# A change to a kernel

A Trainium2 kernel in Tile. Each change is traced through the code before it is run; then its result is given, and at the end why.

## The inputs

From the reference program:

~~~python
D_MODEL = 1024
BATCH = 1
SEQ = 256
DEPTH = 2
HEAD_DIM_ATTN = 64
N_HEADS_SB = 8
N_HEADS_DIL = 8
WIDTH_SB = N_HEADS_SB * HEAD_DIM_ATTN
WIDTH_DIL = N_HEADS_DIL * HEAD_DIM_ATTN
ATTN_WIDTH = WIDTH_SB + WIDTH_DIL
DIL_CONFIGS = ((128, 1), (512, 4), (2048, 16))
Q_BLOCK = 128
NUM_BUCKETS = 32
MAX_DISTANCE = 2048
N_HEADS_MLSTM = 8
HEAD_DIM_MLSTM = D_MODEL // N_HEADS_MLSTM
MLSTM_WIDTH = N_HEADS_MLSTM * HEAD_DIM_MLSTM
MLSTM_CHUNK = 128
CONV_WIDTH = 4
FORGET_BIAS_LO = 3.0
FORGET_BIAS_HI = 6.0
D_FF = 2816
N_EVEN = (DEPTH + 1) // 2
N_ODD = DEPTH // 2
EPS = 1e-6
N_EVEN_2 = (DEPTH + 1) // 2
N_ODD_2 = DEPTH // 2
HEAD_DIM = 64
NEG = -1e30
BIG = 1e30
NORM_EPS = 1e-6
N_BUCKETS = 32
MAX_DISTANCE_2 = 1024
N_BIAS_HEADS = 8
NSA_HEADS = 8
NSA_KV_HEADS = 2
NSA_GROUP = NSA_HEADS // NSA_KV_HEADS
CMP_LEN = 32
CMP_STRIDE = 16
CMP_HIDDEN = 256
SLC_BLOCK = 64
SLC_TOPN = 16
NSA_WINDOW = 512
NSA_QBLOCK = 128
MOBA_HEADS = 8
MOBA_BLOCK = 256
MOBA_TOPK = 3
MLA_HEADS = 4
def setup_inputs(seed=0):
    out = dict(first_inputs(seed))
    for name, value in second_inputs(seed + 1).items():
        if name != "x":
            out[name + "_2"] = value
    return out
def setup_inputs(seed=0):
    import zlib
    import numpy as np
    out = dict(_drawn_inputs(seed))
    spreads = {}
    factors = {'mlstm_head_g': 3.473,
     'rel_table_2': 3.129,
     'final_norm_2': 8.362,
     'norm_mix_2': 8.0,
     'norm_ffn_2': 3.498,
     'nsa_pos_k_2': 8.0,
     'nsa_pos_v_2': 8.0,
     'nsa_ck_w1_2': 4.53,
     'nsa_ck_w2_2': 5.074,
     'mla_q_norm_2': 8.0,
     'mla_kv_norm_2': 8.0,
     'mla_w_q_up_2': 3.111,
     'swa_sinks_2': 46.57}
    for name, (base, spread) in spreads.items():
        noise = np.random.default_rng([zlib.crc32(name.encode()), seed]).standard_normal(out[name].shape)
        drawn = base * np.exp(spread * noise) if base else spread * noise
        out[name] = jnp.asarray(drawn.astype(out[name].dtype))
    for name, factor in factors.items():
        out[name] = (out[name] * factor).astype(out[name].dtype)
    return out
~~~

## The kernel

This version passes the check below. Parts that the changes do not touch are left out, as marked.

~~~python
import math
from contextlib import ExitStack
import numpy as np
import concourse.bass as bass
import concourse.tile as tile
from concourse import mybir
import concourse._compat as _compat
def _warn_once_fixed(msg, *args, **kwargs):
    kwargs.pop("level", None)
_compat.warn_once_per_call_stack = _warn_once_fixed
# ... lines 11 to 16 stand in the diff
PSUM = bass.MemoryType.PSUM
T = 256
D = 1024
K = 8
FF = 2816
EPS = 1e-6
NEG = -1e30
def _bucket(dist, max_distance):
    d = np.maximum(dist, 1).astype(np.float32)
    lg = np.log((d / np.float32(16)).astype(np.float32)).astype(np.float32)
    lg = (lg / np.float32(math.log(max_distance / 16)) * np.float32(16)).astype(np.float32)
    return np.where(dist < 16, np.maximum(dist, 0), np.minimum(16 + lg.astype(np.int32), 31))
def _constants():
    c = {}
    i = np.arange(128)
    r, q = i[:, None], i[None, :]
    f = np.float32
# ... lines 34 to 40 stand in the diff
    c["c_sq"] = sq
    u = np.arange(384)
    delta = 255 - u
    oh = np.zeros((32, 2, 384), f)
    add = np.zeros((8, 2, 384), f)
    for j, md in enumerate((2048, 1024)):
        b = _bucket(np.maximum(delta, 0), md)
        oh[b, j, u] = 1.0
        oh[:, j, delta < 0] = 0.0
    cnt = ((delta <= 128).astype(int) + (delta % 4 == 0) + (delta % 16 == 0))
    with np.errstate(divide="ignore"):
        add[:, 0] = np.where((delta < 0) | (cnt == 0), NEG, np.log(np.maximum(cnt, 1)))
    add[:, 1] = np.where(delta < 0, NEG, 0.0)
    c["c_oh"] = oh
    c["c_add"] = add
    z = np.zeros((128, 256), f)
    z[np.arange(256)[None, :] > 128 + i[:, None]] = NEG
    c["c_causal"] = z
    rep = np.zeros((128, 128 + 8), f)
# ... lines 60 to 64 left out
    lc = np.zeros((128, 2, 2, 32), f)
    for j, win in enumerate((512, 128)):
        b = _bucket(np.arange(win), 1024)
        for o, q in enumerate((1, 0)):
            for p in range(128):
                n = np.bincount(b[q * 128 + p + 1:], minlength=32)
                with np.errstate(divide="ignore"):
                    lc[p, j, o] = np.where(n > 0, np.log(np.maximum(n, 1)), NEG)
    c["c_lc"] = lc
    inv = (10000.0 ** (-(np.arange(0, 64, 2, dtype=np.float32)) / np.float32(64))).astype(f)
    ang = (np.arange(T, dtype=f)[:, None] * inv[None, :]).astype(f).T
    rope = np.zeros((64, 2, T), f)
# ... lines 77 to 85 stand in the diff
    def __init__(self, ctx, tc, A):
        self.tc, self.nc, self.A, self.ctx = tc, tc.nc, A, ctx
        self.NR, self.NS = 5, 3
        self.const = ctx.enter_context(tc.tile_pool(name="const", bufs=1))
        self.raw = ctx.enter_context(tc.tile_pool(name="raw", bufs=self.NR))
        self.spl = ctx.enter_context(tc.tile_pool(name="spl", bufs=self.NS))
        self.wk = ctx.enter_context(tc.tile_pool(name="wk", bufs=1))
        self.psum = ctx.enter_context(tc.tile_pool(name="psum", bufs=1, space=PSUM))
# ... lines 94 to 98 left out
        self.srt = None
# ... lines 100 to 104 left out
    def pump(self, defer=False):
        nc = self.nc
        if self.late:
            nc.vector.tensor_tensor(*self.late, OP.subtract)
            self.late = None
        while True:
            moved = False
            if self.n_load < len(self.queue) and self.n_load - self.n_split < self.NR:
                src, a, b = self.queue[self.n_load]
                t = self.raw.tile([128, a, b], FT, name="raw", tag="raw")
                nc.sync.dma_start(t, src)
                self.raws[self.n_load] = t
                self.n_load += 1
                moved = True
            if self.n_split < self.n_load and self.n_split - self.n_used < self.NS:
                src, a, b = self.queue[self.n_split]
                t = self.raws.pop(self.n_split)
                hi = self.spl.tile([128, a, b], FR, name="whi", tag="whi")
                lo = self.spl.tile([128, a, b], FR, name="wlo", tag="wlo")
                self.spls[self.n_split] = (hi, lo)
                self.n_split += 1
                moved = True
                if defer:
                    nc.scalar.activation(hi, t, AF.Copy)
                    self.late = lo, t, hi.bitcast(FT)
                    return
                self.split(hi, lo, t)
            if not moved:
                return
    def get(self, i=0, pump=True):
        if pump or self.late and self.n_split - 1 <= self.n_used + i:
            self.pump()
        return self.spls[self.n_used + i]
    def used(self, pump=True, defer=False):
        self.spls.pop(self.n_used)
        self.n_used += 1
        if pump:
            self.pump(defer)
    def split(self, hi, lo, x):
        self.nc.scalar.activation(hi, x, AF.Copy)
        self.nc.vector.tensor_tensor(lo, x, hi.bitcast(FT), OP.subtract)
    def mm3(self, out, w, wi, x, xi, start, stop):
        mm = self.nc.tensor.matmul
        (wh, wl), (xh, xl) = w, x
        mm(out, wh[wi], xh[xi], start=start, stop=False, skip_group_check=True)
        mm(out, wh[wi], xl[xi], start=False, stop=False, skip_group_check=True)
        mm(out, wl[wi], xh[xi], start=False, stop=stop, skip_group_check=True)
    def mm3s(self, todo, k):
        mm = self.nc.tensor.matmul
        for low in range(2):
            for out, (wh, wl), wi, (xh, xl), first in todo:
                if low:
                    mm(out, wh[:, k, wi], xl[:, k, :], start=False, stop=(k == K - 1), skip_group_check=True)
                else:
                    mm(out, wh[:, k, wi], xh[:, k, :], start=(first and k == 0), stop=False, skip_group_check=True)
                    mm(out, wl[:, k, wi], xh[:, k, :], start=False, stop=False, skip_group_check=True)
    def mm(self, out, w, x, start=True, stop=True):
        self.nc.tensor.matmul(out, w, x, start=start, stop=stop, skip_group_check=True)
    def bank(self, name="pw"):
        return self.psum.tile([128, 512], FT, name=name, tag="w", bufs=4)
    def abank(self, i, name="pa"):
        return self.psum.tile([128, 512], FT, name=name, tag=f"a{i}", bufs=1)
    def acc(self):
        return [self.abank(i, "pacc") for i in range(4)]
    def small(self, name, shape, src):
        t = self.const.tile(shape, FT, name=name)
        self.nc.gpsimd.dma_start(t, src)
        return t
    def bcast_rows(self, src, dims):
        return bass.AP(tensor=src.tensor, offset=src.offset, ap=[[0, 128]] + dims)
    def setup(self):
        nc, A, c = self.nc, self.A, self.const
# ... lines 177 to 181 left out
        ones = c.tile([128, 128], FT, name="ones")
        nc.gpsimd.memset(ones, 1.0)
        self.ones = ones
# ... lines 185 to 188 left out
        ident = c.tile([128, 128], FT, name="ident")
        nc.gpsimd.affine_select(out=ident, in_=ones, pattern=[[1, 128]], compare_op=OP.is_equal, fill=0.0, base=0,
                                channel_multiplier=-1)
        self.ident = ident
        self.x = self.wk.tile([128, K, T], FT, name="x", tag="x")
        nc.scalar.preload_act_table_set("silu_and_others")
        self.free_b = False
        return xin
    def setup_gains(self):
        nc, c = self.nc, self.const
        p = self.bank("pgain")
        nc.tensor.transpose(p[:, 0:96], self.grow, self.ident[0:96, 0:96])
# ... lines 201 to 204 left out
    def setup_late(self):
        nc, A, c = self.nc, self.A, self.const
        rows = {}
        for i, names in enumerate((("ada_b_2", "norm_mix_2", "norm_ffn_2"),
# ... lines 209 to 212 left out
            for name in names:
                v = A[name]
                m = int(np.prod(v.shape)) // 128
                nc.gpsimd.dma_start(t[n:n + m, :], bass.AP(tensor=v.tensor, offset=v.offset, ap=[[128, m], [1, 128]]))
                rows[name] = (i, n, m)
                n += m
            rows[i] = (t, n)
        csq = c.tile([128, 4, 128], FT, name="csq")
        nc.gpsimd.dma_start(csq, A["c_sq"][:, 0:4, :])
# ... lines 222 to 228 stand in the diff
        self.cw2 = c.tile([128, 2, 2, 64], FT, name="cw2")
        for i, n2 in enumerate(("nsa_ck_w2_2", "nsa_cv_w2_2")):
            nc.gpsimd.dma_start(self.cw2[:, i], A[n2][0].rearrange("(k p) d -> p k d", p=128))
# ... lines 232 to 238 stand in the diff
        for i in range(2):
            t, n = rows[i]
            p = self.bank("pprow")
            nc.tensor.transpose(p[:, 0:n], t[0:n, :], self.ident[0:n, 0:n])
# ... lines 243 to 246 left out
        self.cr = c.tile([128, 3, 128], FR, name="csr")
        nc.gpsimd.tensor_copy(self.cr[:, 0, :], self.ident)
# ... lines 249 to 253 left out
        self.gfin = cols("final_norm_2")
        self.cw = cols("mlstm_conv_w").rearrange("p (j m) -> p j m", j=4)
        self.hg = cols("mlstm_head_g")
        self.gq, self.gkv = cols("mla_q_norm_2"), cols("mla_kv_norm_2")
# ... lines 258 to 265 stand in the diff
        gain = self.nxt[0] == "gain"
        if gain:
            self.xh = self.wk.tile([128, K, T], FR, name="xnh")
            self.xl = self.wk.tile([128, K, T], FR, name="xnl")
            self.xn = (self.xh, self.xl)
        def copy(q):
            p = self.abank(q)
            for b in range(2):
                for k in range(2):
                    kk = 2 * q + k
                    nc.tensor.transpose(p[:, k * 256 + b * 128: k * 256 + b * 128 + 128],
                                        xin[:, b, kk * 128:(kk + 1) * 128], self.ident)
# ... lines 278 to 280 left out
            if gain:
                for k in range(2):
                    g = self.g[:, self.nxt[1], 2 * q + k:2 * q + k + 1]
                    nc.scalar.activation(self.xh[:, 2 * q + k, :], p[:, k * 256:(k + 1) * 256], AF.Copy, scale=g)
# ... lines 285 to 295 left out
        self.pump(True)
        for q in (2, 3):
            copy(q)
        self.pump(True)
        self.warm(9)
        for q in (2, 3):
            self.pre_low(q)
        self.pump()
        for q in range(4):
            self.square(self.x[:, 2 * q:2 * q + 2, :], q == 0, q == 3, nc.vector)
    def prepare(self):
        nc, A = self.nc, self.A
        self.strips = {}
        for j, table in ((0, A["rel_bias"]), (1, A["rel_table_2"])):
# ... lines 310 to 329 left out
            for q in range(4):
                p = self.bank("pstrip")
                self.mm(p, self.flip, f[:, 2 * q:2 * q + 2, :])
                nc.scalar.activation(s[:, 2 * q:2 * q + 2, :], p.rearrange("p (h j) -> p h j", h=2), AF.Copy)
            for i in ((0,), (1, 2))[j]:
                if i == 2:
                    nc.gpsimd.affine_select(out=s, in_=s, pattern=[[0, 8], [1, 256]], compare_op=OP.is_gt, fill=NEG,
# ... lines 337 to 341 left out
        nc, A, ap = self.nc, self.A, self.ph
# ... lines 343 to 380 left out
    def rsqrt(self, u, shape):
# ... lines 382 to 385 left out
        stt, tt = nc.vector.scalar_tensor_tensor, nc.vector.tensor_tensor
# ... lines 387 to 390 left out
        stt(t, t, 25.244674682617188, a, op0=OP.add, op1=OP.mult)
        stt(t, t, -42.85636520385742, a, op0=OP.add, op1=OP.mult)
        stt(y, t, 49.0879020690918, y, op0=OP.add, op1=OP.mult)
        return y
    def square(self, src, first, last, eng=None):
        tt = (eng or self.nc.gpsimd).tensor_tensor
# ... lines 397 to 400 left out
        sq = self.wk.tile([128, 512], FT, name="sq", bufs=2)
# ... lines 402 to 406 left out
    def r_cols(self, ps, n=D, s=None):
        v = self.wk.tile([128, 2], FT, name="st_v", bufs=2)
        self.col_sums(ps, self.sums if s is None else s, col=self.ones[:, 0:1])
# ... lines 410 to 414 left out
    def col_sums(self, ps, s, first=True, last=True, col=None):
# ... lines 416 to 419 left out
    def eps_cols(self, ps, v=None):
# ... lines 421 to 425 left out
    def r_rows(self, ps, y, name="rB"):
# ... lines 427 to 429 left out
    def pre_pair(self, q):
# ... lines 431 to 453 left out
        sq = wk.tile([128, 512], FT, name="sq", bufs=2)
# ... lines 455 to 467 left out
    def pre_sums(self, q):
# ... lines 469 to 471 left out
        sq = self.sqs.pop(q)
# ... lines 473 to 485 left out
    def pre_end(self):
# ... lines 487 to 493 left out
        self.rc = self.rsqrt(self.psr[:, 0:2], [128, 2])
# ... lines 495 to 497 left out
        _, l, j, _ = self.nxt
        shift = self.mod[:, l, 24 * j:24 * j + 8]
        xg = self.xg
        for q in range(4):
# ... lines 502 to 508 left out
            for k in (2 * q, 2 * q + 1):
                nc.vector.scalar_tensor_tensor(self.xl[:, k, :], xg[:, k, :], shift[:, k:k + 1],
                                               self.xh[:, k, :].bitcast(FT), op0=OP.add, op1=OP.subtract)
        self.xn = (self.xh, self.xl)
    def moe_prep(self, l):
        nc = self.nc
        self.srow = self.wk.tile([128, D], FT, name="srow", tag="t8a")
        self.srt = self.wk.tile([128, 16], FT, name="srt")
        shift = [self.mod[:, l, 24 + k:25 + k].to_broadcast([128, 128]) for k in range(K)]
        for q in range(2):
            p = self.bank("psrow")
            for k in range(4):
                self.mm(p[:, k * 128:(k + 1) * 128], shift[4 * q + k], self.ident, start=(k == 0))
            nc.scalar.activation(self.srow[:, q * 512:(q + 1) * 512], p, AF.Copy)
# ... lines 523 to 525 left out
        nc.vector.tensor_copy(self.srt, p[:, 0:16])
        nc.scalar.preload_act_table_set("sigmoid_and_others")
# ... lines 528 to 533 left out
    def post_scale(self):
        k, tile = self.post.pop(0)
        self.nc.scalar.activation(self.og[:, k, :], tile, AF.Copy, scale=self.post_g[:, k:k + 1])
    def post_add(self, i, k, tile, scale=True):
        nc, wk = self.nc, self.wk
        if i % 2 == 0:
            self.sqp = wk.tile([128, 512], FT, name="sq", bufs=2) if i else self.ss
# ... lines 541 to 544 left out
        if scale and i < 7 and len(self.post) > 1:
            self.post_scale()
        self.sums = [t[:, o:o + T] for t in (self.ss, self.sqp) for o in (0, T)]
    def post_norm(self, ev=None):
# ... lines 549 to 551 left out
        self.pump(True)
        ps = self.bank("prs")
        self.eps_cols(ps, ev)
        self.col_sums(ps, self.sums, False)
        self.warm(6)
        r = self.p_rows(self.bank("prs"), self.rsqrt(ps[:, 0:2], [128, 2]))
        self.free_b = False
        tt = nc.vector.tensor_tensor
        def mult(q):
            s = slice(2 * q, 2 * q + 2)
            tt(og[:, s, :], og[:, s, :], r[:, None, :].to_broadcast([128, 2, T]), OP.mult)
        for k in range(2):
            tt(og[:, k, :], og[:, k, :], r, OP.mult)
            tt(self.x[:, k, :], og[:, k, :], self.x[:, k, :], OP.add)
        for q in range(4):
# ... lines 567 to 572 left out
            if q < 3:
                s = slice(2 * q + 2, 2 * q + 4)
                tt(self.x[:, s, :], og[:, s, :], self.x[:, s, :], OP.add)
            if q:
                self.pre_sums(q - 1)
# ... lines 578 to 587 stand in the diff
        self.free_b = True
        for k in (2 * q, 2 * q + 1):
            nc.vector.scalar_tensor_tensor(self.x[:, k, :], tiles[k], gate[:, k:k + 1], self.x[:, k, :],
                                           op0=OP.mult, op1=OP.add)
        self.pre_pair(q)
# ... lines 593 to 609 left out
    def ffn(self, l, j):
        with self.tc.tile_pool(name="ff", bufs=1) as fp:
# ... lines 612 to 614 left out
    def _ffn(self, l, j, fp):
# ... lines 616 to 619 left out
        h, ps = {}, {}
        st = {}
        def gate_up(f, which):
            w = self.get()
            p = self.bank(("pg", "pu")[which])
            for m in range(2):
                for k in range(K):
                    self.mm3(p[:, m * 256:(m + 1) * 256], w, (slice(None), k, slice(m * 128, (m + 1) * 128)),
                             xn, (slice(None), k, slice(None)), start=(m == 0 and k == 0), stop=(k == K - 1))
# ... lines 629 to 631 left out
            ps[f, which] = p
# ... lines 633 to 635 left out
        def evac(f):
            g, u = ps.pop((f, 0)), ps.pop((f, 1))
            sg = fp.tile([128, 512], FT, name="sg", bufs=2)
            nc.vector.tensor_tensor(sg.rearrange("p (m t) -> p m t", m=2), g.rearrange("p (m t) -> p m t", m=2),
                                    st["r"][:, None, :].to_broadcast([128, 2, T]), OP.mult)
            nc.scalar.activation(sg, sg, AF.Silu)
            nc.vector.tensor_tensor(sg, sg, u, OP.mult)
            hi = fp.tile([128, 512], FR, name="hh", bufs=2)
            lo = fp.tile([128, 512], FR, name="hl", bufs=2)
            self.split(hi, lo, sg)
            h[f] = (hi, lo)
        def down(f):
            w = self.get()
            hh = h.pop(f)
# ... lines 650 to 655 left out
            for i, (kk, m) in enumerate(order):
                self.mm3(acc[m // 2][:, (m % 2) * 256:(m % 2) * 256 + 256],
                         w, (slice(None), kk, slice(m * 128, (m + 1) * 128)),
# ... lines 659 to 719 left out
        for _ in range(2):
# ... lines 721 to 765 left out
    def fill_out(self, acc, x, r, c, pump=True, order=range(4)):
# ... lines 767 to 777 left out
    def run(self, *gens):
        for g in gens:
            for _ in g:
                pass
# ... lines 782 to 804 left out
    def pv(self, o, h, v, w, first=True):
# ... lines 806 to 853 left out
    def attn0(self):
        nc, wk, tc = self.nc, self.wk, self.tc
        with tc.tile_pool(name="at0", bufs=1) as ap:
# ... lines 857 to 861 left out
            def done(g, j):
                def f(p):
# ... lines 864 to 868 left out
                    else:
                        V[g] = ap.tile([128, 2, 256], FT, name="v", bufs=3)
                        for b in range(2):
                            nc.scalar.activation(V[g][:, b, :], p[:, b * 256:(b + 1) * 256], AF.Copy,
                                                 scale=st["c"][:, b:b + 1])
# ... lines 874 to 877 left out
            first = self.proj_first(xn)
# ... lines 879 to 902 left out
            def sel(h):
# ... lines 904 to 997 left out
    def mlstm(self):
        nc, wk, tc, A = self.nc, self.wk, self.tc, self.A
        with tc.tile_pool(name="ml0", bufs=1) as ap:
# ... lines 1001 to 1003 left out
            turn = iter([1, 0, 2, 3])
            more = self.alt(0, 1)
            def bank():
                i = next(turn, None)
                return more() if i is None else self.abank(i, "pf")
# ... lines 1009 to 1014 left out
            first = self.proj_first(xn)
            rc = self.r_cols(self.abank(2))
# ... lines 1017 to 1134 left out
            scale = 1.0 / math.sqrt(128)
            def s0(h):
                q, k = Q[h // 2][:, 0, h % 2, :], Q[h // 2][:, 1, h % 2, :]
                e = self.bank("pe")
                sel = self.ident[0:8, h:h + 1].to_broadcast([8, 128])
# ... lines 1140 to 1166 left out
            def s2(h):
# ... lines 1168 to 1183 left out
                if a:
                    hs = ap.tile([128, 2, T], FT, name="ml_h", bufs=2)
                    sq = ap.tile([128, 512], FT, name="ml_sq")
# ... lines 1187 to 1191 left out
            def s3(h):
# ... lines 1193 to 1195 left out
                hs, sq = st[j, "h"]
# ... lines 1197 to 1207 left out
            def s4(h):
# ... lines 1209 to 1212 left out
                hs, _ = st.pop((j, "h"))
# ... lines 1214 to 1265 left out
    def ada_finish(self):
        nc = self.nc
        if self.ada_n < 48:
            self.ada_end = 48
            with self.tc.tile_pool(name="adaf", bufs=1) as ap:
# ... lines 1271 to 1292 left out
    def ev(self):
        nc, wk, tc, A = self.nc, self.wk, self.tc, self.A
        with tc.tile_pool(name="ev", bufs=1) as ap:
# ... lines 1296 to 1307 left out
            def done_q(c):
                def f(p):
                    nc.scalar.activation(qk[:, 2 * c:2 * c + 2, :], p.rearrange("p (a t) -> p a t", a=2), AF.Copy,
                                         scale=0.125)
# ... lines 1312 to 1321 left out
            def done_b(g, j):
                def f(p):
                    if j == 0:
                        Q[g] = ap.tile([128, 4, T], FT, name="qkb", bufs=2)
                    if j < 2:
                        nc.scalar.activation(Q[g][:, 2 * j:2 * j + 2, :], p.rearrange("p (a t) -> p a t", a=2), AF.Copy,
                                             scale=(0.125, 1.0)[j])
# ... lines 1329 to 1379 left out
            live = ap.tile([128, 1], FT, name="live")
# ... lines 1381 to 1505 left out
    def low_norm(self, src, nt, g, n, ap, name):
        nc, wk = self.nc, self.wk
        sq = ap.tile([128, nt, T], FT, name=name + "sq")
# ... lines 1509 to 1512 left out
        rc = self.r_cols(self.bank("prs"), n, s=[sq[:, 0, :]])
# ... lines 1514 to 1522 left out
    def od(self):
        nc, wk, tc, A = self.nc, self.wk, self.tc, self.A
        with tc.tile_pool(name="od", bufs=1) as ap:
# ... lines 1526 to 1552 left out
            def done_q(c):
                def f(p):
                    nc.scalar.activation(qk[:, 8 + 2 * c:10 + 2 * c, :], p.rearrange("p (a t) -> p a t", a=2), AF.Copy,
                                         scale=0.125)
# ... lines 1557 to 1569 left out
            def up_q():
                w = self.get()
                qn = self.low["qn"]
                for hp in range(2):
# ... lines 1574 to 1579 left out
                    nc.scalar.activation(qk[:, 2 * hp:2 * hp + 2, :], p.rearrange("p (a t) -> p a t", a=2), AF.Copy,
                                         scale=s192)
# ... lines 1582 to 1593 left out
            def up_kv():
# ... lines 1595 to 1599 left out
                for hp in range(2):
                    p = bank()
                    for a in range(2):
                        h = 2 * hp + a
                        self.mm3(p[:, a * 256:(a + 1) * 256], w, (slice(None), 0, slice(h * 256, h * 256 + 128)),
                                 kvn, (slice(None), 0, slice(None)), start=(a == 0), stop=True)
                    nc.scalar.activation(qk[:, 4 + 2 * hp:6 + 2 * hp, :], p.rearrange("p (a t) -> p a t", a=2), AF.Copy)
                    yield
                for b in range(2):
                    p = bank()
                    wv = [x[:, 0, :].rearrange("p (h c) -> p h c", c=256)[:, :, 128:256] for x in w]
                    self.mm3(p, kvn, (slice(None), 0, slice(b * 128, (b + 1) * 128)), wv,
                             (slice(None), slice(None), slice(None)), start=True, stop=True)
# ... lines 1613 to 1616 left out
            mix = [wk.tile([128, 2, 4, T], FR, name="mixA", tag="t8a")]
# ... lines 1618 to 1639 left out
            def s2(i):
# ... lines 1641 to 1649 left out
                else:
                    h = i - 8
                    if h == 0:
                        mix.append(wk.tile([128, 2, 4, T], FR, name="mixB", tag="xnh"))
# ... lines 1654 to 1658 left out
            self.run(fill)
            self.out_rest(acc, mix, mod=1)
    def plan_moe(self, l):
        A = self.A
# ... lines 1663 to 1670 left out
                self.plan(w[:, 0:2], 2, 1024)
                self.plan(w[:, 2:4], 2, 1024)
    def route(self, ap, also, onehot):
        nc, A = self.nc, self.A
        AX = mybir.AxisListType.X
# ... lines 1676 to 1741 stand in the diff
            if self.srt is None:
                self.moe_prep(l)
# ... lines 1744 to 1767 stand in the diff
            bank = [self.bank() for _ in range(4)]
            def place(e, banks=(1, 1, 2, 3)):
                P = PP[e]
                x = ap.tile([128, K, 512], FR, name="xe", bufs=2)
                for a in range(2):
                    X[e + a] = [x[:, :, i * 256 + a * 128:i * 256 + (a + 1) * 128] for i in range(2)]
                for k in range(K):
                    p = bank[banks[k % 4]]
                    for o, src in ((0, hh), (256, hl)):
                        for b in range(2):
                            self.mm(p[:, o:o + 256], src[:, b, k * 128:(k + 1) * 128],
# ... lines 1779 to 1788 stand in the diff
                PT[e] = ap.tile([128, T], FR, name="PT", bufs=4)
                nc.vector.tensor_scalar(PT[e], p[:, 0:256], io[:, 128:129], None, op0=OP.is_equal)
                WS[e] = ap.tile([128, 1], FT, name="wslot", bufs=4)
                nc.vector.tensor_copy(WS[e], p[:, 256:257])
            def gate_up(e, i):
                for c in range(2):
                    w = self.get(0, False)
                    for k in range(4):
                        self.mm3(bank[i], X[e], (slice(None), 4 * c + k, slice(None)), w, (slice(None), k, slice(None)),
# ... lines 1798 to 1803 stand in the diff
                            self.pump()
# ... lines 1805 to 1812 stand in the diff
                lo = ap.tile([128, 512], FR, name="hel", bufs=2)
                self.split(hi, lo, p)
                H[e] = (hi, lo)
            def down(e):
# ... lines 1817 to 1828 stand in the diff
                    self.used(True, True)
                y = wk.tile([128, 2, D], FR, name="y", tag=("t8a", "t8b")[e % 2])
                yh, yl = y[:, 0], y[:, 1]
                for n in range(2):
                    s = slice(n * 512, (n + 1) * 512)
                    nc.scalar.activation(yh[:, s], ps[n], AF.Copy, scale=WS[e])
                    nc.vector.scalar_tensor_tensor(yl[:, s], ps[n], WS[e], yh[:, s].bitcast(FT), op0=OP.mult,
                                                   op1=OP.subtract)
                Y[e] = (yh, yl)
            def back(e):
                for k in range(K):
                    o = acc[k // 2][:, (k % 2) * 256:(k % 2) * 256 + 256]
                    for i in range(2):
# ... lines 1842 to 1865 stand in the diff
    def overflow(self, l, ap, hh, hl, W, rk, rkT, mxi, acc):
        nc, wk, tc, io, A = self.nc, self.wk, self.tc, self.iota, self.A
        most = nc.values_load(mxi[0:1, 0:1], min_val=0, max_val=T)
        with tc.If(most > 128):
            for e in range(16):
                P = ap.tile([128, 2, 128], FT, name="P2", tag="P", bufs=3)
                nc.vector.scalar_tensor_tensor(P, io[:, None, 0:128].to_broadcast([128, 2, 128]), 128.0,
                                               rk[:, :, e:e + 1].to_broadcast([128, 2, 128]),
                                               op0=OP.add, op1=OP.is_equal)
# ... lines 1875 to 1877 left out
                for k in range(K):
                    p = self.bank("p2")
                    for i, src in enumerate((hh, hl)):
                        for b in range(2):
                            self.mm(p[:, 0:128], src[:, b, k * 128:(k + 1) * 128].bitcast(FT), P[:, b, :],
# ... lines 1883 to 1893 left out
                s = ap.tile([128, 512], FT, name="s2", tag="sge", bufs=2)
# ... lines 1895 to 1897 left out
                for f in range(4):
                    nc.tensor.transpose(p[:, f * 128:(f + 1) * 128], s[:, f * 128:(f + 1) * 128], self.ident)
# ... lines 1900 to 1902 left out
                self.mm(p[:, 0:256], self.ident_r[0:16, e:e + 1].to_broadcast([16, 128]), rkT)
                for b in range(2):
                    self.mm(p[:, 256:257], P[:, b, :], W[:, b, e:e + 1], start=False, stop=(b == 1))
                pt = ap.tile([128, T], FT, name="pt2", tag="hel", bufs=2)
                nc.vector.tensor_scalar(pt, p[:, 0:256], -128.0, io[:, 128:129], op0=OP.add, op1=OP.is_equal)
                ws = ap.tile([128, 1], FT, name="ws2", tag="wslot", bufs=4)
                nc.vector.tensor_copy(ws, p[:, 256:257])
                ps = [self.bank("p2"), self.bank("p2")]
                w = s2[:, 2048:4096].rearrange("p (k c) -> p k c", k=2)
                for c in range(2):
                    nc.sync.dma_start(w, A["moe_w_down_2"][l, e].rearrange("(k p) c -> p k c", p=128)[:, 2 * c:2 * c + 2])
                    for f in range(2):
                        ff = 2 * c + f
                        for n in range(2):
                            self.mm(ps[n], hT[:, ff * 128:(ff + 1) * 128], w[:, f, n * 512:(n + 1) * 512],
                                    start=(ff == 0), stop=(ff == 3))
                y = wk.tile([128, D], FT, name="y2", tag="t8a")
                for n in range(2):
                    nc.scalar.activation(y[:, n * 512:(n + 1) * 512], ps[n], AF.Copy, scale=ws)
# ... lines 1922 to 1926 left out
    def final(self):
        self.store(self.xg, self.rc)
    def store(self, x, r=None):
        nc = self.nc
        i = 0
        for b in range(2):
            for q in range(2):
                p = self.bank("pout")
                for k in range(4):
                    nc.tensor.transpose(p[:, k * 128:(k + 1) * 128], x[:, 4 * q + k, b * 128:(b + 1) * 128], self.ident)
# ... lines 1937 to 1945 left out
def body(tc, A, out, stages=STAGES):
# ... lines 1947 to 1954 left out
    with ExitStack() as ctx:
        P = Prog(ctx, tc, A)
        P.out = out
# ... lines 1958 to 1966 left out
        P.nxt = need[stages[0]]
# ... lines 1968 to 1972 left out
        else:
            with tc.tile_pool(name="ff", bufs=1) as P.fp:
# ... lines 1975 to 1996 left out
_OUTS = [((1, T, D), "float32")]
def kernel(**inputs):
# ... lines 1999 to 2001 left out
    arrays, A = {}, {}
# ... lines 2003 to 2005 left out
        A[name] = nc.dram_tensor(f"in_{name}_dram", a.shape, mybir.dt.from_np(a.dtype), kind="ExternalInput").ap()
    for name, a in _constants().items():
        arrays[name] = a
        A[name] = nc.dram_tensor(name, a.shape, mybir.dt.from_np(a.dtype), kind="ExternalInput").ap()
    shape, dtype = _OUTS[0]
# ... lines 2011 to 2015 left out
~~~

## The check

Each version is built for the chip and then run in the instruction-level simulator with its race detector on. The run must end, and the outputs must be finite and agree with the reference within bounds. A version can fail by a data race, a semaphore race, a deadlock, NaN or inf, wrong values, a read of memory that it has not written, or a refusal by the build. The simulator fills memory that was never written with NaN and refuses most reads of bytes that still belong to an earlier tile. Tile gives a tile its slot at its first write; tiles of one tag take their slots in the order in which the code first writes them, while other ready work may be reordered; a deadlock over slots is found when the kernel is built. The race detector takes semaphore waits and drains, with what follows from them, as order. Queue order serves between TensorE's matmuls and transposes, except in the row-tile case below; on another engine it does not order a compute instruction's write after an earlier compute instruction's read, whatever the distance. It also counts as data races, when nothing orders them, two engines on one PSUM bank and 32-partition quadrant, reads included; two matmuls from different row tiles of one tiling mode into one bank and quadrant; and two Pool instructions in which different Q7 cores both read or both write the same 16 partitions, the cores being counted from each operand's start partition. A wait on an engine's compute instruction covers its earlier compute instructions. Most reads of SBUF or PSUM bytes last written under another tensor's name are refused, padding included.

## Change 1, to the kernel above

~~~diff
--- before.py
+++ after.py
@@ -11,6 +11,7 @@
 _compat.log.warn_once_per_call_stack = _warn_once_fixed
 FT = mybir.dt.float32
 FR = mybir.dt.float32r
+BF = mybir.dt.bfloat16
 I32 = mybir.dt.int32
 AF = mybir.ActivationFunctionType
 OP = mybir.AluOpType
@@ -34,7 +35,7 @@
     sq = np.zeros((128, 6, 128), f)
     sq[:, 0] = np.where(r >= q, -1.0, 0.0)
     sq[:, 1] = -1.0
-    sq[:, 2] = np.where(r < q, 1.0, 0.0)
+    sq[:, 2] = np.where(r < q, 1.0, 0.0) + 1024.0 * (r == q)
     sq[:, 3] = r + q == 127
     sq[:, 4] = np.where(r < q, 0.0, NEG)
     sq[:, 5] = np.where(r <= q, 0.0, NEG)
@@ -77,9 +78,11 @@
     rope[:, 0] = np.concatenate([np.cos(ang), np.cos(ang)])
     rope[:, 1] = np.concatenate([-np.sin(ang), np.sin(ang)])
     c["c_rope"] = rope
-    it = np.zeros((128, 129), f)
+    it = np.zeros((128, 273), f)
     it[:, :128] = np.arange(128)
     it[:, 128] = np.arange(128)
+    it[:, 145:] = 1024 + np.arange(128)
+    it[:, 129:145] = -np.finfo(f).tiny * np.tri(4, k=-1).reshape(1, 16)
     c["c_iota"] = it
     return c
 class Prog:
@@ -222,7 +225,8 @@
         neg = self.wk.tile([128, 2, 128], FT, name="neg", tag="t8a")
         nc.gpsimd.dma_start(neg, A["c_sq"][:, 4:6, :])
         self.csq = csq
-        self.negtri, self.negone, self.tri, self.flip = (csq[:, i, :] for i in range(4))
+        self.negtri, self.negone, _, self.flip = (csq[:, i, :] for i in range(4))
+        self.count = c.tile([128, 2, 128], BF, name="count")
         self.wif = self.small("wif", [128, K, 16], A["mlstm_w_in"][0][:, 4096:4112].rearrange("(k p) c -> p k c", p=128))
         self.bg = self.small("bg", [8, 2], A["mlstm_b_gates"][0].rearrange("(j h) -> h j", j=2))
         self.wng = self.small("wng", [128, K, 24], A["ev_w_in_2"][0][:, 1280:1304].rearrange("(k p) c -> p k c", p=128))
@@ -232,7 +236,7 @@
         self.rep = self.small("rep", [128, 136], A["c_rep"])
         self.rw = self.small("rw", [128, K, 16], A["router_w_2"].rearrange("(k p) e -> p k e", p=128))
         self.rb = self.small("rb", [128, 16], self.bcast_rows(A["router_b_2"], [[1, 16]]))
-        self.iota = self.small("iota", [128, 129], A["c_iota"])
+        self.iota = self.small("iota", [128, 273], A["c_iota"])
         self.dram = self.ctx.enter_context(self.tc.tile_pool(name="dram", bufs=1, space=bass.MemoryType.DRAM))
         yield
         pcol = c.tile([128, 2, 128], FT, name="pcol")
@@ -258,8 +262,8 @@
         self.pos = pcol[:, 1, rows["nsa_pos_k_2"][1]:rows["nsa_pos_k_2"][1] + 32].rearrange("p (i j) -> p i j", i=2)
         self.ada_c = cols("c_2")
         nc.scalar.activation(self.ada_c, self.ada_c, AF.Silu)
-        self.dn = c.tile([128, 4], FT, name="dn")
-        nc.gpsimd.tensor_scalar(self.dn, self.iota[:, 0:4], -1.0, 4.0, op0=OP.mult, op1=OP.add)
+        nc.gpsimd.tensor_copy(self.count[:, 0, :], csq[:, 2, :])
+        nc.gpsimd.tensor_copy(self.count[:, 1, :], self.ones)
         yield
     def load_x(self, xin):
         nc = self.nc
@@ -578,10 +582,10 @@
         self.pre_sums(3)
         self.pre_end()
         self.pump()
-    def warm(self, n):
+    def warm(self, n, after=None):
         p = self.bank("pwarm")
-        for _ in range(n):
-            self.mm(p[:, 0:128], self.ident, self.ident)
+        for i in range(n):
+            self.mm(p[:, 0:128], self.ident, self.ident if i or after is None else after)
     def mod_pair(self, tiles, l, j, q):
         nc = self.nc
         gate = self.mod[:, l, 24 * j + 16:24 * j + 24]
@@ -1676,66 +1680,62 @@
         def new(name, shape):
             return ap.tile(shape, FT, name="rt_" + name)
         rb, p = self.rb, self.prt
+        tt, stt = nc.vector.tensor_tensor, nc.vector.scalar_tensor_tensor
         aff = new("aff", [128, 2, 16])
         for b in range(2):
-            nc.vector.scalar_tensor_tensor(aff[:, b, :], p[:, b * 16:b * 16 + 16], self.rc[:, b:b + 1], self.srt,
-                                           op0=OP.mult, op1=OP.add)
+            stt(aff[:, b, :], p[:, b * 16:b * 16 + 16], self.rc[:, b:b + 1], self.srt, op0=OP.mult, op1=OP.add)
         nc.scalar.activation(aff, aff, AF.Sigmoid)
-        next(also, None)
-        tt = nc.vector.tensor_tensor
-        bi = new("bi", [128, 8, 4])
+        next(also)
+        tie = self.iota[:, 129:145].rearrange("p (i j) -> p i j", i=4)
+        bi, gs = new("bi", [128, 8, 4]), new("gs", [128, 2, 4])
+        d, n = new("d", [128, 8, 4, 4]), new("n", [128, 8, 4])
+        dg, ng = new("dg", [128, 2, 4, 4]), new("ng", [128, 2, 4])
+        sel = new("sel", [128, 8, 4])
+        def larger(n, x, d, g):
+            tt(d, x[:, :, None, :].to_broadcast([128, g, 4, 4]), x[:, :, :, None].to_broadcast([128, g, 4, 4]),
+               OP.subtract)
+            next(also)
+            tt(d, d, tie[:, None].to_broadcast([128, g, 4, 4]), OP.is_gt)
+            nc.vector.tensor_reduce(n, d, axis=AX, op=OP.add)
         tt(bi.rearrange("p (b g) i -> p b (g i)", b=2), aff, rb[:, None, :].to_broadcast([128, 2, 16]), OP.add)
-        dn = self.dn
-        dnb = dn[:, None, :].to_broadcast([128, 8, 4])
-        def first(x, n, m, eq, v):
-            nc.vector.tensor_reduce(m, x, axis=AX, op=OP.max)
-            next(also, None)
-            tt(eq, x, m[:, :, None].to_broadcast([128, n, 4]), OP.is_equal)
-            tt(eq, eq, dn[:, None, :].to_broadcast([128, n, 4]), OP.mult)
-            nc.vector.tensor_reduce(v, eq, axis=AX, op=OP.max)
-            next(also, None)
-            tt(eq, eq, v[:, :, None].to_broadcast([128, n, 4]), OP.is_equal)
-        m1, m2, v1 = new("m1", [128, 8]), new("m2", [128, 8]), new("v1", [128, 8])
-        e1, e2, b2 = new("e1", [128, 8, 4]), new("e2", [128, 8, 4]), new("b2", [128, 8, 4])
-        first(bi, 8, m1, e1, v1)
-        nc.vector.scalar_tensor_tensor(b2, e1, NEG, bi, op0=OP.mult, op1=OP.add)
-        first(b2, 8, m2, e2, v1)
-        gs = new("gs", [128, 2, 4])
-        tt(gs.rearrange("p b g -> p (b g)"), m1, m2, OP.add)
-        gm, gv, ge = new("gm", [128, 2]), new("gv", [128, 2]), new("ge", [128, 2, 4])
-        first(gs, 2, gm, ge, gv)
-        M = new("M", [128, 2, 16])
-        Mv = M.rearrange("p b (g i) -> p (b g) i", g=4)
-        tt(Mv, e1, e2, OP.add)
-        tt(Mv, Mv, ge.rearrange("p b g -> p (b g)")[:, :, None].to_broadcast([128, 8, 4]), OP.mult)
+        larger(n, bi, d, 8)
+        self.warm(8, d[:, 0:8].rearrange("p g i j -> p (g i j)"))
+        stt(sel, n, 1.5, bi, op0=OP.is_lt, op1=OP.mult)
+        nc.vector.tensor_reduce(gs.rearrange("p b g -> p (b g)"), sel, axis=AX, op=OP.add)
+        nc.vector.tensor_scalar(sel, n, 1.5, None, op0=OP.is_lt)
+        larger(ng, gs, dg, 2)
+        M = ap.tile([128, 2, 16], BF, name="rt_M")
+        stt(M.rearrange("p b (g i) -> p (b g) i", g=4),
+            ng.rearrange("p b g -> p (b g)")[:, :, None].to_broadcast([128, 8, 4]), 0.5, sel, op0=OP.is_lt, op1=OP.mult)
+        p = self.bank("prk")
+        tri, ones = self.count[:, 0, :], self.count[:, 1, :]
+        self.mm(p[:, 0:32], tri, M.rearrange("p b e -> p (b e)"), stop=False)
+        self.mm(p[:, 16:32], ones, M[:, 0, :], start=False)
+        for b in range(2):
+            self.mm(p[:, 32:48], ones, M[:, b, :], start=False)
+        cnt = p[:, 0:32].rearrange("p (b e) -> p b e", b=2)
+        onehot(0, cnt)
+        rk = new("rk", [128, 2, 16])
+        nc.vector.tensor_scalar(rk, cnt, -1024.0, -1.0, op0=OP.add, op1=OP.max)
+        self.rk = rk
+        self.run(also)
         W = new("W", [128, 2, 16])
         tt(W, aff, M, OP.mult)
         ws = new("ws", [128, 2])
         nc.vector.tensor_reduce(ws, W, axis=AX, op=OP.add)
         nc.vector.reciprocal(ws, ws)
         tt(W, W, ws[:, :, None].to_broadcast([128, 2, 16]), OP.mult)
-        p = self.bank("prk")
-        self.mm(p[:, 0:16], self.tri, M[:, 0, :])
-        self.mm(p[:, 16:32], self.tri, M[:, 1, :], start=False, stop=False)
-        self.mm(p[:, 16:32], self.ones, M[:, 0, :], start=False)
-        self.mm(p[:, 32:48], self.ones, M[:, 0, :], start=False, stop=False)
-        self.mm(p[:, 32:48], self.ones, M[:, 1, :], start=False)
-        rk = new("rk", [128, 2, 16])
-        nc.vector.scalar_tensor_tensor(rk, p[:, 0:32].rearrange("p (b e) -> p b e", b=2), 1.0, M, op0=OP.add, op1=OP.mult)
-        nc.vector.tensor_scalar(rk, rk, -1.0, None, op0=OP.add)
-        self.rk = rk
-        onehot(0)
-        self.run(also)
         mx = new("mx", [128, 1])
         nc.vector.tensor_reduce(mx, p[:, 32:48], axis=AX, op=OP.max)
         mxi = ap.tile([128, 1], I32, name="rt_mxi")
         nc.vector.tensor_copy(mxi, mx)
-        p = self.bank("prkT")
-        for b in range(2):
-            nc.tensor.transpose(p[0:16, b * 128:(b + 1) * 128], rk[:, b, :], self.ident)
-        rkT = ap.tile([16, T], FR, name="rt_rkT")
-        nc.vector.tensor_copy(rkT, p[0:16, 0:256])
-        return W, rkT, mxi
+        def turned(p):
+            for b in range(2):
+                nc.tensor.transpose(p[0:16, b * 128:(b + 1) * 128], rk[:, b, :], self.ident)
+            rkT = ap.tile([16, T], FR, name="rt_rkT")
+            nc.vector.tensor_copy(rkT, p[0:16, 0:256])
+            return rkT
+        return W, turned, mxi
     def moe(self, l):
         nc, wk, tc = self.nc, self.wk, self.tc
         with tc.tile_pool(name="moe", bufs=1) as ap:
@@ -1744,24 +1744,40 @@
             hh = wk.tile([128, 2, D], FR, name="hh2", tag="xnh")
             hl = wk.tile([128, 2, D], FR, name="hl2", tag="xnl")
             def tokens():
-                for i in range(4):
-                    q, b = divmod(i, 2)
-                    s = slice(q * 512, (q + 1) * 512)
-                    t = ap.tile([128, 512], FT, name="htok", tag="sge", bufs=2)
-                    nc.vector.scalar_tensor_tensor(t, self.pxt[i], self.rc[:, b:b + 1], self.srow[:, s],
+                t = [ap.tile([128, 512], FT, name="htok", tag=g, bufs=2) for g in ("sge", "sge", "hel", "hel")]
+                part = [(divmod(i, 2)[1], slice(i // 2 * 512, i // 2 * 512 + 512)) for i in range(4)]
+                def high(i):
+                    b, s = part[i]
+                    nc.scalar.activation(hh[:, b, s], t[i], AF.Copy)
+                for i in (2, 3):
+                    b, s = part[i]
+                    nc.scalar.activation(t[i], self.pxt[i], AF.Copy, scale=self.rc[:, b:b + 1])
+                    nc.gpsimd.tensor_tensor(t[i], t[i], self.srow[:, s], OP.add)
+                for i in (0, 1):
+                    b, s = part[i]
+                    nc.vector.scalar_tensor_tensor(t[i], self.pxt[i], self.rc[:, b:b + 1], self.srow[:, s],
                                                    op0=OP.mult, op1=OP.add)
-                    nc.scalar.activation(hh[:, b, s], t, AF.Copy)
+                    high(i)
+                    nc.gpsimd.tensor_tensor(hl[:, b, s], t[i], hh[:, b, s].bitcast(FT), OP.subtract)
                     yield
-                    nc.vector.tensor_tensor(hl[:, b, s], t, hh[:, b, s].bitcast(FT), OP.subtract)
-                    yield
+                nc.scalar.preload_act_table_set("silu_and_others")
+                self.pump(True)
+                for i in (2, 3):
+                    high(i)
+                yield
+                for i in (2, 3):
+                    b, s = part[i]
+                    nc.vector.tensor_tensor(hl[:, b, s], t[i], hh[:, b, s].bitcast(FT), OP.subtract)
             also = tokens()
             io = self.iota
             X, PT, WS, H, Y, PP = {}, {}, {}, {}, {}, {}
-            def onehot(e):
-                PP[e] = ap.tile([128, 2, 2, 128], FR, name="P", bufs=3)
-                nc.vector.tensor_tensor(PP[e], io[:, None, None, 0:128].to_broadcast([128, 2, 2, 128]),
-                                        self.rk[:, :, e:e + 2, None].to_broadcast([128, 2, 2, 128]), OP.is_equal)
-            W, rkT, mxi = self.route(ap, also, onehot)
+            def onehot(e, cnt=None):
+                shape = [128, 2, 2, 128]
+                PP[e] = ap.tile(shape, FR, name="P", bufs=3)
+                slot, at = (io[:, 0:128], self.rk) if cnt is None else (io[:, 145:273], cnt)
+                nc.vector.tensor_tensor(PP[e], slot[:, None, None, :].to_broadcast(shape),
+                                        at[:, :, e:e + 2, None].to_broadcast(shape), OP.is_equal)
+            W, turned, mxi = self.route(ap, also, onehot)
             rk = self.rk
             self.srt = None
             acc = self.acc()
@@ -1779,10 +1795,9 @@
                                     P[:, b].rearrange("p e s -> p (e s)"), start=(o == 0 and b == 0), stop=(b == 1))
                     nc.scalar.activation(x[:, k, :], p, AF.Copy)
                     yield
-            def slots(e):
+            def slots(e, p=bank[0]):
                 a = e % 2
                 P = PP[e - a]
-                p = bank[0]
                 self.mm(p[:, 0:256], self.ident_r[0:16, e:e + 1].to_broadcast([16, 128]), rkT)
                 for b in range(2):
                     self.mm(p[:, 256:257], P[:, b, a, :].bitcast(FT), W[:, b, e:e + 1], start=False, stop=(b == 1))
@@ -1798,6 +1813,8 @@
                                  start=(c == 0 and k == 0), stop=(c == 1 and k == 3))
                         if k == 1:
                             next(more, None)
+                            if e == 1 and i == 0:
+                                (slots, turn)[c](0, bank[2 + c])
                             if i == 1 and c == 0:
                                 H[e] = ap.tile([128, 512], FT, name="sge", bufs=2)
                                 nc.scalar.activation(H[e], bank[0], AF.Silu)
@@ -1805,8 +1822,7 @@
                     if i == 1 and c == 1:
                         nc.vector.tensor_tensor(H[e], H[e], bank[1], OP.mult)
                     self.used(True, True)
-            def turn(e):
-                p = bank[1]
+            def turn(e, p=bank[1]):
                 for f in range(4):
                     nc.tensor.transpose(p[:, f * 128:(f + 1) * 128], H[e][:, f * 128:(f + 1) * 128], self.ident)
                 hi = ap.tile([128, 512], FR, name="heh", bufs=2)
@@ -1817,12 +1833,12 @@
                 ps = bank[2:4]
                 for c in range(2):
                     w = self.get(0, False)
-                    for f in range(2):
-                        for n in range(2):
-                            ff = 2 * c + f
-                            self.mm3(ps[n], H[e], (slice(None), slice(ff * 128, (ff + 1) * 128)),
-                                     w, (slice(None), f, slice(n * 512, (n + 1) * 512)), start=(ff == 0), stop=(ff == 3))
-                        if f == 0:
+                    for i in range(4):
+                        f, n = divmod(i, 2)[::1 - 2 * c]
+                        ff = 2 * c + f
+                        self.mm3(ps[n], H[e], (slice(None), slice(ff * 128, (ff + 1) * 128)),
+                                 w, (slice(None), f, slice(n * 512, (n + 1) * 512)), start=(ff == 0), stop=(ff == 3))
+                        if i == 1:
                             if e < 15:
                                 (slots, turn)[c](e + 1)
                             self.pump()
@@ -1842,24 +1858,24 @@
                         self.mm(o, Y[e][i][:, k * 128:(k + 1) * 128], PT[e],
                                 start=(e == 0 and k % 2 == 0 and i == 0), stop=(e == 15 and i == 1))
             self.run(place(0, (0, 1, 2, 3)))
+            rkT = turned(bank[0])
             onehot(2)
             self.pump()
-            for e in range(18):
+            for e in range(17):
                 if e < 16:
                     if e % 2 == 0:
                         more = place(e + 2) if e + 2 < 16 else iter(())
                     gate_up(e, 0)
-                if e >= 2:
+                if 2 <= e < 16:
                     back(e - 2)
                 if e < 16:
                     gate_up(e, 1)
                     if e % 2 == 0 and e + 4 < 16:
                         onehot(e + 4)
-                if e == 0:
-                    slots(0)
-                    turn(0)
-                elif e <= 16:
+                if 0 < e <= 16:
                     down(e - 1)
+            for e in (14, 15):
+                back(e)
             self.pump()
             self.overflow(l, ap, hh, hl, W, rk, rkT, mxi, acc)
             self.mod_add(self.tiles(acc), l, 1)
~~~

### Trace

1. The hunks in order.
- `BF` dtype is added.
- `c_sq[:,2]` gets 1024 on its diagonal.
- `c_iota` widens to 273 columns: `129:145` is a tie mask, `145:273` is 1024+slot.
- `self.tri` is dropped, and `self.count` (bf16 [128,2,128]) is added in `const`.
- `iota` is loaded at the new width.
- `dn` is replaced by two Pool copies into `count`.
- `warm` takes an optional moving operand.
- `route` is rewritten with pairwise counting, bf16 `M`, rank matmuls in bank "prk", `onehot(0, cnt)` from PSUM, and the transpose deferred to `turned`.
- `tokens` uses four tiles on tags sge and hel, moves some work to Pool and ACT, and adds a `pump(True)`.
- `slots` and `turn` take a bank, and expert 0's pair moves into `gate_up(1,0)`.
- `down` reorders its products.
- `turned(bank[0])` follows `place(0)`.
- The loop becomes `range(17)` with `back(14)` and `back(15)` after it.

2. Constants. 273-145=128 matches `1024 + np.arange(128)`. `np.tri(4,k=-1).reshape(1,16)` broadcasts into 16 columns. The load shape `[128, 273]` equals the array's. The old readers `io[:,128:129]` and `io[:,0:128]` see unchanged values.

3. `count`. The tile is written by `tensor_copy(self.count[:, 0, :], csq[:, 2, :])` and the copy from `self.ones`. Both sources are SBUF, both start at partition 0, and both are written earlier (the `csq` DMA and the `ones` memset). 0, 1 and 1024 are exact in bf16. Could another reader of `self.tri` or `self.dn` remain? The printed lines have none; omitted lines are not guessed at.

4. Does the pairwise count reproduce the first-maximum rule? `d[g,i,j] = x[j]-x[i]` is compared with `tie[i,j]`, which is -tiny for j<i and zero otherwise. So `n[i]` counts larger values plus equal earlier ones. `n<1.5` keeps the top two with ties to the lower index, as the two `first` calls did. `gs` sums two kept values and two zeros, equal to m1+m2. `ng<0.5` keeps one group. Shapes: `d` is [128,8,4,4] reduced to `n` [128,8,4]; `dg` is [128,2,4,4] reduced to `ng` [128,2,4]. The masks hold for the second call.

5. `next(also)` has no default; does it run past the end? `tokens` yields at i=0, at i=1, and after the two `high` calls: three. `route` calls it after the sigmoid and once in each of two `larger` calls: three. `run(also)` then does the last part. No StopIteration arises.

6. `warm(8, d...)`. `d[:,0:8]` flattens to 128 columns, matching `p[:,0:128]`. `d` is fully written by the `is_gt` before it, and nothing overwrites it afterwards, since the second call uses `dg`. Does the extra w bank block? Before it, the code has already issued the reads of `prt` (in `aff`) and of all four `pxt` (two trips of `tokens`), so no bank among these has its release behind this write.

7. Rank matmuls. `p[:,0:32]` starts with first_mm, which clears the whole bank's bits on the quadrants written. `p[:,16:32]` then adds. The first `p[:,32:48]` finds clear bits and overwrites, and the second adds; this is the zero-region rule the Trainium skill's PSUM page states. With lhsT = tri, row q receives (earlier selected) + 1024·M[q]. A selected token has 1024+rank; an unselected one at most 255. `rk = max(cnt-1024, -1)` gives rank or -1, as before. For tokens of b=1 the whole of b=0 is added through `ones`. Operands are bf16 on both sides.

8. `onehot(0, cnt)`. `in0` is SBUF and `cnt` is the only PSUM input, within the VectorE limit of one. 1024..1151 matches ranks 0..127; rank 128 and above and unselected tokens match none. `io` is bound before `route` is called.

9. `tokens`. First-write order on tag hel: t[2], t[3]; on sge: t[0], t[1]. Each tag has two slots. ACT scales t[2], t[3] from PSUM, and Pool adds `srow` from SBUF in place, so Pool touches no PSUM. `high(0)` writes `hh`, and Pool subtracts into `hl`, all at partition 0. The halves: i=0 (b0, 0:512), i=1 (b1, 0:512), i=2 (b0, 512:1024), i=3 (b1, 512:1024). All four parts of both tiles are written before `place(0)` reads them, since `run(also)` finishes the last two. The Pool, ACT and Vector accesses are tracked by Tile.

10. The new `pump(True)` leaves at most one `late` subtract. The next `pump` emits it first, before any new raw load, so a raw slot is not requested ahead of its last reader. `self.pump()` stands after `onehot(2)`, before any `get`.

11. `turned(bank[0])` comes after `place(0)` has used bank 0 at k=0 and k=4 and ACT has read it. `rk` is written. `rkT` is a cell variable bound before the first `slots`. `mx` reads "prk" earlier in code order than the four new w tiles are first written, so its bank can be freed.

12. Expert 0. Loop e=1, i=0: c=0 gives `slots(0, bank[2])`, c=1 gives `turn(0, bank[3])`. Is either bank busy? `place(2)` k=2,3 used banks 2 and 3 in `gate_up(0,1)`, and ACT reads them. At e=1, i=0 the generator's k=4,5 go to bank 1, and the gate sum is in bank 0. `H[0]` was finished at the end of `gate_up(0,1)`. Banks 2 and 3 are then used by place k=6,7 and by `down(0)`, after the readers in code order. `H[0]`, `PT[0]` and `WS[0]` all exist before `down(0)`. The sge slots hold H[0] and H[1]; H[2] follows `turn(1)`.

13. `down`. For c=0, (f,n) = 00,01,10,11; for c=1 the reversed pair gives 00,10,01,11. Every (ff,n) occurs once. The ff=0 products come first for each n and ff=3 last. In `down(0)`, `slots(1)` uses bank 0 and `turn(1)` bank 1, both already evacuated.

14. Loop tail. `back(0)`..`back(13)` run at e=2..15; e=16 does `down(15)`; then `back(14)`, `back(15)`. Y[15] on t8b needs Y[13] free, last read by `back(13)` at e=15. Y[14] sits on t8a. PT has four slots; at `slots(15)` the live ones are 14 and 15 plus at most the one just read. A middle trip, e=6: `back(4)`, then PP[10] takes the slot of PP[4], last read by `slots(5)` in `down(4)` at e=5. No cycle forms.

15. Space. `const` gains 576+512 bytes per partition less `dn`; the moe pool gains a few hundred. The total cannot be formed from the printed lines.

16. No fault was found. The riskiest access is `onehot(0, cnt)` reading ranks from PSUM with the 1024 offset. It is closed by the diagonal in `sq[:, 2]` together with columns `145:273`. Next is expert 0's move to banks 2 and 3, closed by place using bank 1 in `gate_up(1,0)`. Space and unseen readers of removed names remain as risk. The forecast is that the version passes.

Verdict before the run: it passes the check (chance of passing: 83 in 100).

### Result

The version passed the check.

## Why change 1 passed

A near version deadlocked:

~~~text
DeadlockException: Deadlock detected!
Tile raw_13880 (needed by I-13881, InstDMACopy from kernel.py::118) is waiting for a slot of tag 'raw' (without tag= or offset=, a tile's tag is its name) of pool 'raw' (bufs=5); all of that tag's slots are held by raw_13017, raw_13119, raw_13246, raw_13431, raw_13791.
Tile prkT_13872 (needed by I-13873, InstMatmult from kernel.py::1735) is waiting for a slot of tag 'w' of pool 'psum' (bufs=4); all of that tag's slots are held by pw_13827, pw_13828, pw_13829, pw_13830.
If the tiles on a line above must be live at the same time, raise bufs= for their tag or give some of them another tag.
  line 2029, in kernel: with tile.TileContext(nc) as tc:
~~~

From that version to this one:

~~~diff
--- before.py
+++ after.py
@@ -1730,6 +1730,5 @@
         mxi = ap.tile([128, 1], I32, name="rt_mxi")
         nc.vector.tensor_copy(mxi, mx)
-        def turned():
-            p = self.bank("prkT")
+        def turned(p):
             for b in range(2):
                 nc.tensor.transpose(p[0:16, b * 128:(b + 1) * 128], rk[:, b, :], self.ident)
@@ -1860,5 +1859,5 @@
                                 start=(e == 0 and k % 2 == 0 and i == 0), stop=(e == 15 and i == 1))
             self.run(place(0, (0, 1, 2, 3)))
-            rkT = turned()
+            rkT = turned(bank[0])
             onehot(2)
             self.pump()
~~~

The easiest place to break was the deferred transpose of the ranks. `bank = [self.bank() for _ in range(4)]` makes four tiles of tag "w", and `bank` allocates that tag with `bufs=4`. `place(0, (0, 1, 2, 3))` writes all four, and all four serve up to the last expert (`slots(15)` and `turn(15)` in `down(14)`, then `down(15)`), so the tag has no slot to give until `slots(15)` is done with `bank[0]`.

The near version's `turned()` asked for one more: `p = self.bank("prkT")`. Its message says so: prkT_13872 waits on tag 'w', whose slots are held by pw_13827 to pw_13830, "pw" being the default name in `bank`. The four cannot be released before `slots`, which needs `rkT`, which needs prkT: a cycle. The raw_13880 line is likely a consequence: the `rkT` copy on Vector cannot run, and the deferred `lo` subtract, written after it on Vector, keeps a raw slot.

In this version `rkT = turned(bank[0])` asks for no further slot of tag "w". It writes a tile that already exists, after the Copy reads of `place(0)`, and Tile orders that reuse. The rule is the code's `bufs=4`, with the message confirming it. "prk" does not add a fifth tile: `mx` and `onehot(0, cnt)` read it before the four are written.

On a chip. No chip run of this version is shown, and a pass in the simulator leaves that open.

The trace in hindsight. The forecast was right. Step 11 decided it: it saw that `turned(bank[0])` reuses a bank whose `place(0)` reads at k=0 and k=4 come earlier, and that "prk" can be freed. It did not count the four "w" slots, so it never said that a fresh tile there would deadlock, and step 16 named other accesses as riskiest.

Recounted: three yields against three `next(also)` calls; PP[10] takes PP[4]'s slot; `count` and `iota` add 512+576 bytes.

The pass settles step 15's space doubt and step 3's about other readers of `self.tri` and `self.dn`. Step 6 leans partly on left-out lines, those that make `prt` and `pxt`.

To carry over. When a change moves work to after a set of long-lived tiles is first written, count that tag's slots: if those tiles fill `bufs` and none of them can be released before the moved work is done, the moved work must reuse one of them, or `bufs` be raised or another tag used, rather than ask for a new tile of that tag as it stands.
